# A change to a kernel

A Trainium2 kernel in Tile. Each change is traced through the code before it is run; then its result is given, and at the end why.

## The inputs

From the reference program:

~~~python
D_MODEL = 1024
BATCH = 1
SEQ = 256
DEPTH = 2
D_MIX = D_MODEL
SB_WIDTH = D_MIX // 2
CONV_WIDTH = D_MIX - SB_WIDTH
SB_HEAD_DIM = 64
SB_HEADS = SB_WIDTH // SB_HEAD_DIM
CONV_K = 3
Q_BLOCK = 128
D_FF = 7 * D_MODEL // 2
N_EXPERTS = 8
TOP_K = 2
D_PLE = 256
N_DENSE = (DEPTH + 1) // 2
N_MOE = DEPTH // 2
D_IN_PROJ = 3 * SB_WIDTH + 3 * CONV_WIDTH
EPS = 1e-6
kernel_name = "hybrid_stickbreak_shortconv_moe_ple"
_drawn_inputs = setup_inputs
def setup_inputs(seed: int = 0) -> dict:
    key = jax.random.key(seed)
    ks = jax.random.split(key, 24)
    def nrm(k, shape, scale):
        return jax.random.normal(k, shape, jnp.float32) * scale
    def gain(k, shape):
        return 1.0 + 0.02 * jax.random.normal(k, shape, jnp.float32)
    return {
        "x": nrm(ks[0], (BATCH, SEQ, D_MODEL), 1.0),
        "p": nrm(ks[1], (DEPTH, BATCH, SEQ, D_PLE), 1.0),
        "mix_norm_g": gain(ks[2], (DEPTH, D_MODEL)),
        "w_in": nrm(ks[3], (DEPTH, D_MODEL, D_IN_PROJ), D_MODEL ** -0.5),
        "q_norm_g": gain(ks[4], (DEPTH, SB_HEAD_DIM)),
        "k_norm_g": gain(ks[5], (DEPTH, SB_HEAD_DIM)),
        "conv_w": nrm(ks[6], (DEPTH, CONV_K, CONV_WIDTH), CONV_K ** -0.5),
        "conv_b": nrm(ks[7], (DEPTH, CONV_WIDTH), 0.02),
        "attn_out_g": gain(ks[8], (DEPTH, SB_WIDTH)),
        "conv_out_g": gain(ks[9], (DEPTH, CONV_WIDTH)),
        "w_o": nrm(ks[10], (DEPTH, D_MIX, D_MODEL), D_MIX ** -0.5),
        "ffn_norm_g": gain(ks[11], (DEPTH, D_MODEL)),
        "dense_w1": nrm(ks[12], (N_DENSE, D_MODEL, D_FF), D_MODEL ** -0.5),
        "dense_w3": nrm(ks[13], (N_DENSE, D_MODEL, D_FF), D_MODEL ** -0.5),
        "dense_w2": nrm(ks[14], (N_DENSE, D_FF, D_MODEL), D_FF ** -0.5),
        "router_w": nrm(ks[15], (N_MOE, D_MODEL, N_EXPERTS), D_MODEL ** -0.5),
        "moe_w1": nrm(ks[16], (N_MOE, N_EXPERTS, D_MODEL, D_FF), D_MODEL ** -0.5),
        "moe_w3": nrm(ks[17], (N_MOE, N_EXPERTS, D_MODEL, D_FF), D_MODEL ** -0.5),
        "moe_w2": nrm(ks[18], (N_MOE, N_EXPERTS, D_FF, D_MODEL), D_FF ** -0.5),
        "ple_norm_g": gain(ks[19], (DEPTH, D_MODEL)),
        "ple_gate_w": nrm(ks[20], (DEPTH, D_MODEL, D_MODEL), D_MODEL ** -0.5),
        "ple_proj_w": nrm(ks[21], (DEPTH, D_PLE, D_MODEL), D_PLE ** -0.5),
    }
def setup_inputs(seed=0):
    import zlib
    import numpy as np
    out = dict(_drawn_inputs(seed))
    spreads = {}
    factors = {'q_norm_g': 3.925,
     'k_norm_g': 7.594,
     'attn_out_g': 2.98,
     'conv_out_g': 2.71,
     'ple_norm_g': 29.512,
     'ffn_norm_g': 3.111}
    for name, (base, spread) in spreads.items():
        noise = np.random.default_rng([zlib.crc32(name.encode()), seed]).standard_normal(out[name].shape)
        drawn = base * np.exp(spread * noise) if base else spread * noise
        out[name] = __import__('jax').numpy.asarray(drawn.astype(out[name].dtype))
    for name, factor in factors.items():
        out[name] = (out[name] * factor).astype(out[name].dtype)
    return out
~~~

## The kernel

This version passes the check below. Parts that the changes do not touch are left out, as marked.

~~~python
from contextlib import ExitStack
import concourse.bass as bass
import concourse.tile as tile
from concourse import mybir
from concourse._compat import with_exitstack
F32 = mybir.dt.float32
BF16 = mybir.dt.bfloat16
F32R = mybir.dt.float32r
I32 = mybir.dt.int32
AF = mybir.ActivationFunctionType
ALU = mybir.AluOpType
AX = mybir.AxisListType
PSUM = bass.MemoryType.PSUM
P = 128
D = 1024
S = 256
NT = S // P
KD = D // P
NE = 8
NH = 8
DH = 64
NB = 7
PART = 1024
NPART = 5
LOADS = (9, 14)
EMB = 2
EPS = 1e-6
G_MIX, G_FFN, G_PLE = 0, 16, 32
G_ATT, G_CONV = 48, 56
C_W, C_B = 64, 88
G_Q, G_K = 96, 98
ROUTER = 100
NPAR = 164
C_ID, C_LT, C_IOTA, C_E = 0, 128, 256, 384
NCONST = 448
@with_exitstack
def trunk(ctx: ExitStack, tc: tile.TileContext, a, out):
    nc = tc.nc
    pool = lambda name, bufs=1, **k: ctx.enter_context(tc.tile_pool(name=name, bufs=bufs, **k))
    const = pool("const")
    state = pool("state")
    rawp = pool("rawp", 14)
    wp = pool("wp", NPART)
    xp = pool("xp", 1)
    small = pool("small", 2)
    junkp = pool("junkp", 1)
    acc = pool("acc", 4, space=PSUM)
    mm = pool("mm", 2, space=PSUM)
    tp = pool("tp", 2, space=PSUM)
    tc.keep_in_program_order(nc.scalar.preload_act_table_set("natural_log_exp_and_others"))
    par = const.tile([P, NPAR], F32, name="par")
    nc.sync.dma_start(par, a["par"])
    cst = const.tile([P, NCONST], F32, name="cst")
    ident = cst[:, C_ID:C_ID + P]
    lt = cst[:, C_LT:C_LT + P]
    iota = cst[:, C_IOTA:C_IOTA + P]
    elow = cst[:, C_E:C_E + 64].rearrange("p (e f) -> p e f", f=NE)
    mhalf = const.tile([P, 8], F32, name="mhalf")
    nc.vector.memset(mhalf, -0.5)
    gtr = const.tile([P, P], F32R, name="gtr")
    onesr = const.tile([P, P], F32R, name="onesr")
    one1 = const.tile([P, 1], F32, name="one1")
    nc.vector.memset(one1, 1.0)
    gqk = const.tile([P, 2], F32, name="gqk")
    nc.vector.scalar_tensor_tensor(gqk, par[:, G_Q:G_Q + 2], 0.125, par[:, G_K:G_K + 2],
                                   op0=ALU.mult, op1=ALU.mult)
    h = [state.tile([P, D], F32, name=f"h{t}") for t in range(NT)]
    def load(src, w=2048, n=1):
        raw = rawp.tile([P, w], F32, tag="raw", name="raw")
        for i in range(n):
            cs = slice(i * w // n, (i + 1) * w // n)
            nc.sync.dma_start(raw[:, cs], src[:, cs])
        return raw
    def split(raw, w=PART, pieces=1, eng=nc.vector):
        wh = wp.tile([P, w], F32R, tag="wh", name="wh")
        wl = wp.tile([P, w], F32R, tag="wl", name="wl")
        n = w // pieces
        for i in range(pieces):
            cs = slice(i * n, (i + 1) * n)
            nc.scalar.copy(wh[:, cs], raw[:, cs])
            eng.tensor_sub(wl[:, cs], raw[:, cs], wh[:, cs].bitcast(F32))
        return wh, wl
    def emb(l):
        return [(a["pT"][l].rearrange("p k s -> p (k s)"), S), (a["w_p"][l], D)]
    plan = []
    for l in range(2):
        plan += [(a["w_in"][l, j, hf], 512 if j < 3 else S) for j in range(6) for hf in range(2)]
        plan += [(a["w_o"][l, n, i], 512) for i in range(2) for n in range(2)]
        for e in range(1 if l == 0 else NE):
            up = [a[n] if l == 0 else a[n][e] for n in (("d_w1", "d_w3") if l == 0 else ("m_w1", "m_w3"))]
            dn = a["d_w2"] if l == 0 else a["m_w2"][e]
            plan += [[(w[b, hf], 512) for w in up for hf in range(2)] + [(dn[b, hf], D) for hf in range(2)]
                     + (emb(l) if (l, e, b) in ((0, 0, NB - 2), (1, NE - 1, EMB - 1)) else [])
                     for b in range(NB)]
        plan += [(a["w_g"][l, n, hf], 512) for n in range(2) for hf in range(2)]
    flat = []
    late = []
    for i, x in enumerate(plan):
        if isinstance(x, list):
            flat += x[:4] + late
            late = x[4:]
            if i + 1 == len(plan) or not isinstance(plan[i + 1], list):
                flat += late
                late = []
        else:
            flat.append(x)
    plan = flat
    parts = [(x, c) for x in plan for c in range(-(-x[0].shape[-1] // PART))]
    ready = []
    raws = {}
    used = [0]
    pieces = [2]
    ahead = [NPART]
    def loads(upto):
        for i in range(len(ready), min(upto, len(parts))):
            (src, n), c = parts[i]
            if i not in raws:
                w = src.shape[-1]
                raw = load(src, w, 2 if i < 4 else 1)
                for j in range(-(-w // PART)):
                    raws[i + j] = raw[:, j * PART:min(w, (j + 1) * PART)]
    def prepare(upto, eng=nc.vector):
        loads(upto)
        while len(ready) < min(upto, len(parts)):
            i = len(ready)
            n = parts[i][0][1]
            raw = raws.pop(i)
            ready.append([x.rearrange("p (k n) -> p k n", n=n) for x in split(raw, raw.shape[-1], pieces[0], eng)])
    def weights(src=None, n=None, once=False, keep=0):
        if src is not None:
            width = src.shape[-1]
            raw = load(src, width)
            pw = min(width, PART)
            p = [[x.rearrange("p (k n) -> p k n", n=n) for x in split(raw[:, c:c + pw], pw)]
                 for c in range(0, width, pw)]
        else:
            (src, n), _ = parts[used[0]]
            i0, m = used[0], -(-src.shape[-1] // PART)
            used[0] += m
            prepare(max(i0 + m, i0 + ahead[0] - keep))
            p = ready[i0:i0 + m]
            ready[i0:i0 + m] = [None] * m
        kp = p[0][0].shape[1]
        seen = set()
        def at(k):
            c = k // kp
            if once and c not in seen:
                seen.add(c)
                if c:
                    prepare(i0 + c + ahead[0])
            return [x[:, k % kp, :] for x in p[c]]
        return at
    def mm3(ps, lh, ll, rh, rl, start, stop):
        nc.tensor.matmul(ps, ll, rh, start=start, stop=False)
        nc.tensor.matmul(ps, lh, rl, start=False, stop=False)
        nc.tensor.matmul(ps, lh, rh, start=False, stop=stop)
    def rstd(dst, ss, n):
        ms = small.tile(list(ss.shape), F32, tag="ms", name="ms")
        nc.vector.tensor_scalar(ms, ss, 1.0 / n, EPS, op0=ALU.mult, op1=ALU.add)
        nc.gpsimd.tensor_tensor(dst, ms, mhalf[:, 0:ss.shape[-1]], op=ALU.pow)
    class TokenRstd:
        def __init__(self, src=None):
            self.src = src or h
            self.ss = small.tile([P, 2, NT], F32, tag="ss", name="ss")
            self.r = None
        def part(self, n):
            for t in range(NT):
                junk = junkp.tile([P, 512], BF16, tag="junk", name="junk")
                nc.scalar.activation(junk, self.src[t][:, n * 512:(n + 1) * 512], AF.Square,
                                     accum_out=self.ss[:, n, t:t + 1])
        def done(self):
            nc.vector.tensor_add(self.ss[:, 0, :], self.ss[:, 0, :], self.ss[:, 1, :])
            self.r = small.tile([P, NT], F32, tag="r", name="r")
            rstd(self.r, self.ss[:, 0, :], D)
    def scaled_split(dh, dl, src, g):
        nc.scalar.activation(dh, src, AF.Identity, scale=g)
        nc.vector.scalar_tensor_tensor(dl, src, g, dh.bitcast(F32), op0=ALU.mult, op1=ALU.subtract)
    def x_tiles(raw=False):
        return [rawp.tile([P, KD, S], F32R, tag="raw", name=n) if raw else xp.tile([P, KD, S], F32R, tag=n, name=n)
                for n in ("xh", "xl")]
    class Transposed:
        def __init__(self, g0, other=(mm, "mm"), raw=False, src=None):
            self.g0, self.other, self.src = g0, other, src or h
            self.h, self.l = x_tiles(raw)
            self.rs = TokenRstd(self.src)
        def step(self, k):
            pts = []
            for kk, (pl, tag) in enumerate(((tp, "t"), self.other)):
                pts.append(pl.tile([P, 512], F32, tag=tag, name="pt"))
                for t in range(NT):
                    nc.tensor.transpose(pts[kk][:, t * P:(t + 1) * P],
                                        self.src[t][:, (k + kk) * P:(k + kk + 1) * P], ident)
            for kk in range(2):
                scaled_split(self.h[:, k + kk, :], self.l[:, k + kk, :], pts[kk][:, 0:S],
                             par[:, self.g0 + k + kk:self.g0 + k + kk + 1])
        def rest(self):
            self.step(4)
            self.step(6)
            if ahead[0] < NPART:
                ahead[0] = NPART
                prepare(used[0] - 2 + NPART)
            self.rs.part(0)
            self.rs.part(1)
            self.rs.done()
    def run(chunks, between=()):
        between = dict(between)
        for i, c in enumerate(chunks):
            c()
            for f in between.get(i, ()):
                f()
    def gemm_tokens(xh, xl, k0s, pss, done, srcs=None, first=False, final=False):
        chunks = []
        held = {}
        def chunk(i, t, ks=range(4)):
            if t == 0 and 0 in ks:
                held[i] = weights(*((srcs[i], 512) if srcs is not None else ()))
            if i == 0 and t == 0 and 0 in ks:
                held["ps"] = pss()
            ts = slice(t * P, (t + 1) * P)
            for k in ks:
                kk = k0s[i] + k
                mm3(held["ps"][t], xh[:, kk, ts], xl[:, kk, ts], *held[i](k),
                    start=(i == 0 and k == 0), stop=(i == len(k0s) - 1 and k == 3))
            if i == len(k0s) - 1 and 3 in ks:
                done(t, held["ps"][t])
        def halves(i, t):
            if i == 0:
                held["c"] = [held["ps"][t], *pss(1)]
            for c in range(2):
                cs = slice(c * S, (c + 1) * S)
                ps = held["c"][c][:, 0:S]
                for k in range(4):
                    kk = k0s[i] + k
                    mm3(ps, xh[:, kk, t * P:(t + 1) * P], xl[:, kk, t * P:(t + 1) * P], *[x[:, cs] for x in held[i](k)],
                        start=(i == 0 and k == 0), stop=(i == len(k0s) - 1 and k == 3))
                if i == len(k0s) - 1:
                    done(t, [ps, ps], (c,))
        def both(i):
            for k in range(4):
                for t in range(NT):
                    chunk(i, t, (k,))
        for i in range(len(k0s)):
            if i == 0 and first:
                chunks += [lambda: both(0), lambda: None]
                continue
# ... lines 246 to 249 left out
    def banks(name, pl=acc, tag="acc"):
        return lambda n=NT: [pl.tile([P, 512], F32, tag=tag, name=name) for _ in range(n)]
    def mixer(l, xt, after):
        with tc.tile_pool(name="att", bufs=2) as ap, tc.tile_pool(name="att1", bufs=1) as a1:
            if l == 0:
                xh, xl = x_tiles()
                rs = TokenRstd()
                xsq = rawp.tile([P, KD, S], F32, tag="raw", name="xsq")
                raw = rawp.tile([P, 4, 512], F32, tag="raw", name="raw")
                xr = rawp.tile([P, KD, S], F32, tag="raw", name="xr")
                ready.extend([wp.tile([P, 2, 512], F32R, tag=n, name=n) for n in ("wh", "wl")] for _ in range(2))
                src = plan[0][0].rearrange("p (k n) -> p k n", n=512)
                for k in range(4):
                    nc.sync.dma_start(xr[:, k, :], a["xT"][:, k, :])
# ... lines 264 to 277 left out
            qk = rawp.tile([P, 2, 4, S], F32, tag="raw", name="qk")
            qT, kT = qk[:, 0], qk[:, 1]
            vg = {}
            def v_g():
                if not vg:
                    t = rawp.tile([P, 2, 1024], F32, tag="raw", name="vg")
                    vg["v"] = t[:, 0].rearrange("p (t d) -> p t d", t=NT)
                    vg["g"] = t[:, 1].rearrange("p (c s) -> p c s", c=4)
                return vg["v"], vg["g"]
            qn = rawp.tile([P, 2 * NT, 512], F32, tag="raw", name="qn")
            def tokens_in():
                pq = tp.tile([P, 512], F32, tag="t", name="pq")
                for t in range(NT):
                    nc.tensor.matmul(pq[:, t:t + 1], xsq[:, 0, t * P:(t + 1) * P], one1, start=True, stop=True)
                rs.r = small.tile([P, NT], F32, tag="r", name="r")
                rstd(rs.r, pq[:, 0:NT], D)
                nc.sync.dma_start(cst, a["cst"])
            def consts():
                gt = rawp.tile([P, P], F32, tag="raw", name="gt")
                nc.sync.dma_start(gt, a["gt"])
                nc.gpsimd.tensor_copy(gtr, gt)
                nc.gpsimd.tensor_copy(onesr, one1.broadcast_to([P, P]))
            def load_h():
                for t in range(NT):
                    nc.sync.dma_start(h[t], a["x"][t])
            def qkv_done(j):
                def done(t, ps):
# ... lines 305 to 310 left out
                    s8 = small.tile([P, NH], F32, tag="s8", name="s8")
                    nc.vector.reduce_sum(s8, n.rearrange("p (a d) -> p a d", d=DH), axis=AX.X)
                    r8 = small.tile([P, NH], F32, tag="r8", name="r8")
# ... lines 314 to 319 left out
            def head_T(j, t):
                def go():
                    pt = tp.tile([P, 512], F32, tag="t", name="pt")
                    n = qn[:, j * NT + t, :]
                    for c in range(4):
                        nc.tensor.transpose(pt[:, c * P:(c + 1) * P], n[:, c * P:(c + 1) * P], ident)
                    pv = pt.rearrange("p (c q) -> p c q", q=P)
                    if j == 0:
                        nc.vector.tensor_copy(qT[:, :, t * P:(t + 1) * P], pv)
                    else:
                        nc.scalar.activation(kT[:, :, t * P:(t + 1) * P], pv, AF.Identity, scale=gqk[:, l:l + 1])
                return go
            rbc = a1.tile([P, S], F32, tag="rbc", name="rbc")
            r2bc = a1.tile([P, S], F32, tag="r2bc", name="r2bc")
            def spread():
                rb = a1.tile([P, NT, P], F32, tag="bs", name="rb")
                prb = tp.tile([P, 512], F32, tag="t", name="prb")
                for t in range(NT):
                    nc.vector.tensor_scalar(rb[:, t, :], onesr.bitcast(F32), rs.r[:, t:t + 1], None, op0=ALU.mult)
                    nc.tensor.matmul(prb[:, t * P:(t + 1) * P], rb[:, t, :], ident, start=True, stop=True)
                nc.scalar.copy(rbc, prb[:, 0:S])
                nc.scalar.activation(r2bc, prb[:, 0:S], AF.Square)
            mh, ml = x_tiles(True)
            sqs = [a1.tile([P, S], F32, tag=f"sqs{i}", name="sqs") for i in range(2)]
            def mixed(i, k, src):
                gcol = (G_ATT, G_CONV)[i] + l * 4 + k
                scaled_split(mh[:, i * 4 + k, :], ml[:, i * 4 + k, :], src, par[:, gcol:gcol + 1])
                if k == 0:
                    nc.scalar.activation(sqs[i], src, AF.Square)
                else:
                    sq = ap.tile([P, S], F32, tag="sqk", name="sqk", bufs=1)
                    nc.scalar.activation(sq, src, AF.Square)
                    nc.gpsimd.tensor_add(sqs[i], sqs[i], sq)
            mask = lt.rearrange("p (o q) -> p o q", o=1).broadcast_to([P, 2, P])
            hd = {}
            def two(i):
                return [(i + j, slice(j * DH, (j + 1) * DH)) for j in range(2)]
            def scores(i):
                zs = [acc.tile([P, 512], F32, tag="acc", name="z") for _ in range(2)]
# ... lines 359 to 363 left out
                tt = [ap.tile([P, 384], F32, tag="tt", name="tt", bufs=6) for _ in range(2)]
                for j in range(2):
# ... lines 366 to 368 left out
                    sp = ap.tile([P, 3, P], F32, tag="sp", name="sp", bufs=2)
# ... lines 370 to 372 left out
                    sph = ap.tile([P, 3, P], F32R, tag="sph", name="sph")
                    nc.scalar.copy(sph, sp)
                    spl = ap.tile([P, 3, P], F32R, tag="spl", name="spl")
# ... lines 376 to 378 left out
            def weigh(i):
                sph, spl, lb = hd[i]
                later = acc.tile([P, 512], F32, tag="acc", name="later")
# ... lines 382 to 391 left out
            def values(i):
                v = vg["v"]
                po = tp.tile([P, 512], F32, tag="t", name="po")
                w = [hd.pop(j) for j, _ in two(i)]
                for j, hs in two(i):
                    nc.tensor.matmul(po[hs, 0:S], v[:, 0, j * DH:(j + 1) * DH],
                                     w[j - i].rearrange("p c q -> p (c q)")[:, 0:S], start=True, stop=False)
                for j, hs in two(i):
                    nc.tensor.matmul(po[hs, P:S], v[:, 1, j * DH:(j + 1) * DH], w[j - i][:, 2, :],
                                     start=False, stop=True)
                mixed(0, i // 2, po[:, 0:S])
            held = {}
            def conv_chunk(j, c):
                if c % 2 == 0:
                    held["w"] = weights()
                ps = mm.tile([P, 512], F32, tag="mm", name="pu")
# ... lines 408 to 417 left out
                else:
                    bs = a1.tile([P, S], F32, tag="bs", name="bs")
                    nc.vector.tensor_mul(bs, ps[:, 0:S], rbc)
                    cv = ap.tile([P, S], F32, tag="cv", name="cv")
# ... lines 422 to 433 left out
            for j in range(3):
                cs = gemm_tokens(xh, xl, (0, 4), banks("pj"), qkv_done(j), first=(l == 0 and j == 0))
                chunks += cs
            for j in range(3):
# ... lines 438 to 455 left out
            if l:
                put(8, lambda: tc.keep_in_program_order(
                    nc.scalar.preload_act_table_set("natural_log_exp_and_others")))
            run(chunks, between)
            rm = [None, None]
            wait = []
            def part_rstd(i):
                pss_ = tp.tile([P, 512], F32, tag="t", name="pss")
                for t in range(NT):
                    nc.tensor.matmul(pss_[:, t:t + 1], sqs[i][:, t * P:(t + 1) * P], one1,
                                     start=True, stop=True)
                rm[i] = small.tile([P, NT], F32, tag=f"rm{i}", name="rm")
                rstd(rm[i], pss_[:, 0:NT], 512)
                while wait:
                    wait.pop(0)()
            def out_done(i, n):
                def done(t, ps):
                    def add():
                        hn = h[t][:, n * 512:(n + 1) * 512]
                        nc.vector.scalar_tensor_tensor(hn, ps, rm[i][:, t:t + 1], hn, op0=ALU.mult, op1=ALU.add)
                    if rm[i] is None:
                        wait.append(add)
                    else:
                        add()
                return done
# ... lines 481 to 493 left out
    def hidden_T(m, fp):
        pt = tp.tile([P, 512], F32, tag="t", name="pt")
        for c in range(4):
            nc.tensor.transpose(pt[:, c * P:(c + 1) * P], m[:, c * P:(c + 1) * P], ident)
        th = fp.tile([P, 4, P], F32R, tag="th", name="th")
        tl = fp.tile([P, 4, P], F32R, tag="tl", name="tl")
        pv = pt.rearrange("p (c q) -> p c q", q=P)
        nc.scalar.copy(th, pv)
        nc.vector.tensor_sub(tl, pv, th.bitcast(F32))
        return th, tl
    def dense(l, xt, fill, nxt):
        with tc.tile_pool(name="ffn", bufs=4) as fp:
            xh, xl = xt.h, xt.l
            accs = [[None] * 2 for _ in range(NT)]
            def down_part(b, hf, hts, w, n, t):
                if accs[t][n] is None:
                    accs[t][n] = acc.tile([P, 512], F32, tag="acc", name="y")
                th, tl = hts[t]
                for c in range(2):
                    mm3(accs[t][n], th[:, hf * 2 + c, :], tl[:, hf * 2 + c, :],
                        *[x[:, n * 512:(n + 1) * 512] for x in w(c)],
                        start=(b == 0 and hf == 0 and c == 0),
                        stop=(b == NB - 1 and hf == 1 and c == 1))
            def down(b, hf, hts):
                w = weights()
                for n in range(2):
                    for t in range(NT):
                        down_part(b, hf, hts, w, n, t)
            prev = None
            for b in range(NB):
                ss = {}
                ms = {}
                def gate_done(t, ps):
                    ss[t] = fp.tile([P, 512], F32, tag="s", name="s", bufs=2)
                    nc.scalar.activation(ss[t], ps, AF.Silu, scale=xt.rs.r[:, t:t + 1])
                def up_done(t, ps):
                    ms[t] = fp.tile([P, 512], F32, tag="m", name="m", bufs=2)
                    nc.vector.scalar_tensor_tensor(ms[t], ps, xt.rs.r[:, t:t + 1], ss[t],
                                                   op0=ALU.mult, op1=ALU.mult)
                c1 = gemm_tokens(xh, xl, (0, 4), banks("p1", mm, "mm"), gate_done)
                c3 = gemm_tokens(xh, xl, (0, 4), banks("p3", mm, "mm"), up_done)
                between = {}
                if b == 0:
                    between[0] = [xt.rest]
                elif b == 1:
                    between[0] = [lambda ms=first: prev.extend(hidden_T(ms[t], fp) for t in range(NT))]
                run(c1 + c3, between)
                if b == 0:
                    first, prev = ms, []
                    continue
                down(b - 1, 0, prev)
                hts = [hidden_T(ms[0], fp)]
                down(b - 1, 1, prev)
                if b == NB - 1:
                    fill[0]()
                hts.append(hidden_T(ms[1], fp))
                prev = hts
            for f in fill[1:]:
                f()
            w = [weights(), weights()]
            x = None
            for n in range(2):
                for t in range(NT):
                    for hf in range(2):
                        down_part(NB - 1, hf, prev, w[hf], n, t)
                    if n == 1:
                        if x is None:
# ... lines 561 to 566 left out
    class Parts:
        def __init__(self):
            self.x = {}
        def half(self, n):
            if n not in self.x:
                self.x[n] = rawp.tile([P, 2, NT, 512], F32R, tag="raw", name="hx")
        def part(self, n, t):
            self.half(n)
            hh, hl = self.x[n][:, 0, t, :], self.x[n][:, 1, t, :]
            hn = h[t][:, n * 512:(n + 1) * 512]
            nc.scalar.copy(hh, hn)
            nc.vector.tensor_sub(hl, hn, hh.bitcast(F32))
        def block(self, k, t):
            return [self.x[k // 4][:, i, t, k % 4 * P:(k % 4 + 1) * P] for i in (1, 0)]
    class Route:
        def __init__(self, l):
            self.l = l
            self.rs = TokenRstd()
            self.split = Parts()
            self.split.half(0)
            self.split.half(1)
            self.hT = xp.tile([P, KD, S], F32, tag="xh", name="hT")
            self.lg = [mm.tile([P, 512], F32, tag="mm", name="plg") for _ in range(NT)]
            self.rg = const.tile([P, KD, NE], F32, tag="rg", name="rg")
            nc.vector.tensor_mul(self.rg, par[:, ROUTER:ROUTER + 64].rearrange("p (k e) -> p k e", e=NE),
                                 par[:, G_FFN + l * 8:G_FFN + l * 8 + 8]
                                 .rearrange("p (k o) -> p k o", o=1).broadcast_to([P, KD, NE]))
            self.bits = const.tile([P, 2, P], BF16, tag="bits", name="bits")
            nc.vector.tensor_copy(self.bits[:, 0, :], lt)
            nc.vector.tensor_copy(self.bits[:, 1, :], onesr.bitcast(F32))
        def half(self, n, t):
            pt = tp.tile([P, 4, P], F32, tag="t", name="pt")
            for k in range(4):
                nc.tensor.transpose(pt[:, k, :], h[t][:, (n * 4 + k) * P:(n * 4 + k + 1) * P], ident)
            ts = slice(t * P, (t + 1) * P)
            if t == 0:
                nc.scalar.copy(self.hT[:, n * 4:n * 4 + 4, ts], pt)
            else:
                nc.vector.tensor_copy(self.hT[:, n * 4:n * 4 + 4, ts], pt)
        def step(self, k):
            self.half(0, k // 2)
        def logits(self, n, t):
            for k in range(n * 4, n * 4 + 4):
                nc.tensor.matmul(self.lg[t][:, 0:NE], self.hT[:, k, t * P:(t + 1) * P], self.rg[:, k, :],
                                 start=(k == 0), stop=(k == KD - 1))
        def choose(self, mp, rp):
            self.mp, self.rp = mp, rp
            sh4 = [P, NT, NE, NE]
            lg = rp.tile([P, NT, NE], F32, tag="lg", name="lg")
            nc.scalar.copy(lg[:, 0, :], self.lg[0][:, 0:NE])
            nc.vector.tensor_copy(lg[:, 1, :], self.lg[1][:, 0:NE])
            own = lg.rearrange("p t (e o) -> p t e o", o=1).broadcast_to(sh4)
            oth = lg.rearrange("p t (o f) -> p t o f", o=1).broadcast_to(sh4)
            big = rp.tile(sh4, F32, tag="big", name="big")
            eq = rp.tile(sh4, F32, tag="eq", name="eq")
            nc.vector.tensor_tensor(eq, oth, own, op=ALU.is_equal)
            nc.vector.tensor_tensor(big, oth, own, op=ALU.is_gt)
            eqf = eq.rearrange("p t e f -> p t (e f)")
            nc.vector.tensor_mul(eqf, eqf, cst[:, C_E:C_E + 64].rearrange("p (o x) -> p o x", o=1)
                                 .broadcast_to([P, NT, 64]))
            nc.vector.tensor_add(big, big, eq)
            rank = rp.tile([P, NT, NE], F32, tag="rank", name="rank")
            nc.vector.reduce_sum(rank, big, axis=AX.X)
            sel = mp.tile([P, NT, NE], F32, tag="sel", name="sel")
            selb = rp.tile([P, NT, NE], BF16, tag="selb", name="selb")
            nc.vector.tensor_single_scalar(selb, rank, 1.5, op=ALU.is_lt)
            nc.vector.tensor_single_scalar(sel, rank, 1.5, op=ALU.is_lt)
            pp = tp.tile([P, 512], F32, tag="t", name="ppos")
            ltb, oneb = self.bits[:, 0, :], self.bits[:, 1, :]
            nc.tensor.matmul(pp[:, 0:8], ltb, selb[:, 0, :], start=True, stop=True)
            nc.tensor.matmul(pp[:, 8:16], ltb, selb[:, 1, :], start=True, stop=False)
            nc.tensor.matmul(pp[:, 8:16], oneb, selb[:, 0, :], start=False, stop=True)
            nc.tensor.matmul(pp[:, 16:24], oneb, selb[:, 0, :], start=True, stop=False)
            nc.tensor.matmul(pp[:, 16:24], oneb, selb[:, 1, :], start=False, stop=True)
            pos = mp.tile([P, NT, NE], F32, tag="pos", name="pos")
            nc.vector.tensor_copy(pos.rearrange("p t e -> p (t e)"), pp[:, 0:16])
            self.sel, self.pos, self.lgs, self.cnts = sel, pos, lg, pp
        def counts(self):
            cmax = self.rp.tile([P, 1], F32, tag="cmax", name="cmax")
            nc.vector.reduce_max(cmax, self.cnts[:, 16:24], axis=AX.X)
            self.cnt = self.mp.tile([P, 1], I32, tag="cnt", name="cnt")
            nc.vector.tensor_copy(self.cnt, cmax)
        def gates(self):
            mp, rp, r, lg = self.mp, self.rp, self.rs.r, self.lgs
            bc = lambda c: c.rearrange("p (t o) -> p t o", o=1).broadcast_to([P, NT, NE])
            self.r = mp.tile([P, NT], F32, tag="rk", name="rk")
            nc.vector.tensor_copy(self.r, r)
            nc.vector.tensor_mul(lg, lg, bc(r))
            top = rp.tile([P, NT], F32, tag="top", name="top")
            nc.vector.reduce_max(top, lg, axis=AX.X)
            gate = mp.tile([P, NT, NE], F32, tag="gate", name="gate")
            nc.vector.tensor_sub(gate, lg, bc(top))
            nc.scalar.activation(gate, gate, AF.Exp)
            nc.vector.tensor_mul(gate, gate, self.sel)
            den = rp.tile([P, NT], F32, tag="den", name="den")
            nc.vector.reduce_sum(den, gate, axis=AX.X)
            nc.vector.reciprocal(den, den)
            nc.vector.tensor_mul(gate, gate, bc(den))
            self.gate = gate
    class Gather:
        def __init__(self, rt, pos, es, mp, parts, raw):
            self.rt, self.n, self.mp, self.parts = rt, len(es), mp, parts
            self.sl = mp.tile([P, NT, self.n, P], F32R, tag="sl", name="sl")
            for t in range(NT):
                for i, e in enumerate(es):
                    nc.vector.tensor_scalar(self.sl[:, t, i, :], iota, pos[:, t, e], rt.sel[:, t, e],
                                            op0=ALU.is_equal, op1=ALU.mult)
            self.h, self.l = x_tiles(raw)
        def step(self, k, pl=tp, tag="t", apart=False):
            w = self.n * P
            pts = []
            for kk in range(2):
                if apart or not pts:
                    pt = pl.tile([P, 512], F32, tag=tag, name="pg")
                pts.append(pt[:, 0:w] if apart else pt[:, kk * S:kk * S + w])
                i = 0
                for t in range(NT):
                    for src in self.parts.block(k + kk, t):
                        nc.tensor.matmul(pts[kk], src,
                                         self.sl[:, t, :, :].rearrange("p i s -> p (i s)"),
                                         start=(i == 0), stop=(i == 2 * NT - 1))
                        i += 1
            for kk in range(2):
                gc = G_FFN + self.rt.l * 8 + k + kk
                scaled_split(self.h[:, k + kk, 0:w], self.l[:, k + kk, 0:w], pts[kk],
                             par[:, gc:gc + 1])
        def slots(self, i):
            pt = tp.tile([P, 512], F32, tag="t", name="psl")
            sl = [self.sl[:, t, i, :].bitcast(F32) for t in range(NT)]
            for t in range(NT):
                nc.tensor.transpose(pt[:, t * P:(t + 1) * P], sl[t], ident)
            for t in range(NT):
                nc.tensor.matmul(pt[:, S:S + 1], sl[t], self.rt.r[:, t:t + 1], start=(t == 0), stop=(t == NT - 1))
            slT = self.mp.tile([P, S], F32R, tag="slT", name="slT")
            rk = self.mp.tile([P, 1], F32, tag="rslot", name="rslot")
            nc.scalar.copy(rk, pt[:, S:S + 1])
            nc.scalar.copy(slT, pt[:, 0:S])
            return slT, rk
    def expert_up(ws, b, g, i, rk, fp):
        ts = slice(i * P, (i + 1) * P)
        st = {}
        def chunk(j, hf):
            if hf == 0:
                st[j] = mm.tile([P, 512], F32, tag="mm", name="pe")
# ... lines 711 to 715 left out
            if hf == 1:
                if j == 0:
                    st["s"] = fp.tile([P, 512], F32, tag="s", name="s")
                    nc.scalar.activation(st["s"], st[0], AF.Silu, scale=rk())
                else:
                    st["m"] = fp.tile([P, 512], F32, tag="m", name="m")
                    nc.vector.scalar_tensor_tensor(st["m"], st[1], rk(), st["s"], op0=ALU.mult, op1=ALU.mult)
        return [lambda j=j, hf=hf: chunk(j, hf) for j in range(2) for hf in range(2)], st
    def expert_down(w2, b, ht, ys):
        st = []
        def chunk(hf):
            if hf == 0:
                st.extend(ht())
            if b == 0 and hf == 0:
                ys.extend(acc.tile([P, 512], F32, tag="acc", name="y") for _ in range(2))
            th, tl = st
            w = weights(w2(b, hf), D) if w2 else weights(once=True)
            for c in range(2):
                for n in range(2):
                    mm3(ys[n], th[:, hf * 2 + c, :], tl[:, hf * 2 + c, :],
                        *[x[:, n * 512:(n + 1) * 512] for x in w(c)],
                        start=(b == 0 and hf == 0 and c == 0), stop=(b == NB - 1 and hf == 1 and c == 1))
        return [lambda: chunk(0), lambda: chunk(1)]
    def y_split(ys, y, n):
        if not y:
            t = rawp.tile([P, 2, D], F32R, tag="raw", name="y")
            y.extend((t[:, 0], t[:, 1]))
        ns = slice(n * 512, (n + 1) * 512)
        nc.scalar.copy(y[0][:, ns], ys[n])
        nc.vector.tensor_sub(y[1][:, ns], ys[n], y[0][:, ns].bitcast(F32))
    def combine(hin, hout, y, slT, gcol, n, pl=tp, tag="t", late=None):
        ns = slice(n * 512, (n + 1) * 512)
        for t in range(NT):
            pc = pl.tile([P, 512], F32, tag=tag, name="pc")
            nc.tensor.matmul(pc, slT[:, t * P:(t + 1) * P], y[1][:, ns], start=True, stop=False)
            nc.tensor.matmul(pc, slT[:, t * P:(t + 1) * P], y[0][:, ns], start=False, stop=True)
            add = (lambda t=t, pc=pc: nc.vector.scalar_tensor_tensor(
                hout[t][:, ns], pc, gcol(t), hin[t][:, ns], op0=ALU.mult, op1=ALU.add))
            if late is None:
                add()
            else:
                late.append(add)
    class Moe:
        def __init__(self, rt, m1, mp):
            self.rt, self.m1, self.mp, self.out = rt, m1, mp, None
        def pair(self, p, parts):
            return Gather(self.rt, self.rt.pos, [slice(e, e + 1) for e in (2 * p, 2 * p + 1)], self.mp,
                          parts, p % 2 == 1)
        def route(self):
            mp, rt = self.mp, self.rt
            n = len(ready)
            rt.logits(0, 0)
            rt.logits(0, 1)
            rt.rs.part(0)
            prepare(n + 1)
            rt.half(1, 0)
            rt.half(1, 1)
            rt.logits(1, 0)
            rt.logits(1, 1)
            rt.split.part(1, 0)
            rt.split.part(1, 1)
            loads(n + 2 * LOADS[1])
            rt.choose(self.m1, self.m1)
            g = self.pair(0, rt.split)
            rt.counts()
            rt.rs.part(1)
            rt.rs.done()
            prepare(n + 2)
            for i, k in enumerate(range(0, KD, 2)):
                g.step(k, *((acc, "acc") if i % 2 else (tp, "t")), apart=True)
            rt.gates()
            return g
        def main(self, first, fill):
            mp, rt = self.mp, self.rt
            col = lambda e: slice(e, e + 1)
            g = {0: first}
            sT = {}
            ys = {e: [] for e in range(NE)}
            yp = {e: [] for e in range(NE)}
            ht = None
            split = None
            def back(e, n, **where):
                if self.out is None:
                    t = rawp.tile([P, NT, D], F32, tag="raw", name="hout")
                    self.out = [t[:, 0], t[:, 1]]
                combine(self.out if e else h, self.out, yp[e], sT[e][0], lambda t: rt.gate[:, t, col(e)], n, **where)
            for e in range(NE):
                for b in range(NB):
                    up, st = expert_up(None, b, g[e // 2], e % 2, lambda: sT[e][1], mp)
                    pe_, pb = (e, b - 1) if b else (e - 1, NB - 1)
                    dn = expert_down(None, pb, lambda: ht, ys[pe_]) if pe_ >= 0 else ()
                    up[0]()
                    more = e % 2 == 1 and e < NE - 1
                    if more and b == 4:
                        split = Parts()
                        split.part(0, 0)
                        split.part(0, 1)
                    if more and b == 5:
                        split.part(1, 0)
                        split.part(1, 1)
                    if (e, b) == (0, 1):
                        ht = hidden_T(ht, mp)
                    if b == 0:
                        sT[e] = g[e // 2].slots(e % 2)
                    up[1]()
                    if b == 1 and e:
                        back(e - 1, 0)
                    up[2]()
                    if b == 1 and e:
                        back(e - 1, 1)
                    up[3]()
                    if more:
                        if b == 4:
                            g[e // 2 + 1] = self.pair(e // 2 + 1, split)
                        elif b > 4:
                            g[e // 2 + 1].step((b - 5) * 4)
                            g[e // 2 + 1].step((b - 5) * 4 + 2)
                    if dn:
                        dn[0]()
                    ht = hidden_T(st["m"], mp) if dn else st["m"]
                    if dn:
                        dn[1]()
                        if (e, b) == (NE - 1, EMB):
                            for f in fill:
                                f()
                        if pb == NB - 1:
                            y_split(ys[pe_], yp[pe_], 0)
                            y_split(ys[pe_], yp[pe_], 1)
            e = NE - 1
            ahead[0] = 1
            def down(w, hf, n):
                for c in range(2):
                    mm3(ys[e][n], ht[0][:, hf * 2 + c, :], ht[1][:, hf * 2 + c, :],
                        *[x[:, n * 512:(n + 1) * 512] for x in w(c)], start=False, stop=(hf == 1 and c == 1))
            w = weights()
            down(w, 0, 0)
            down(w, 0, 1)
            w = weights()
            prepare(used[0] + 1)
            for n in range(2):
                down(w, 1, n)
                y_split(ys[e], yp[e], n)
            prepare(used[0] + 2, nc.gpsimd)
            late = []
            back(e, 0)
            back(e, 1, pl=acc, tag="acc", late=late)
            return late
        def over(self):
            rt, mp = self.rt, self.mp
            pos2 = self.m1.tile([P, NT, NE], F32, tag="pos2", name="pos2")
            nc.vector.tensor_single_scalar(pos2, rt.pos, float(-P), op=ALU.add)
            split = Parts()
            for n in range(2):
                for t in range(NT):
                    split.part(n, t)
            with tc.For_i(0, NE, 1) as e:
                ce = bass.ds(e, 1)
                g = Gather(rt, pos2, [ce], mp, split, False)
                for k in range(0, KD, 2):
                    g.step(k)
                slT, rk = g.slots(0)
                ys, y = [], []
                w = lambda name: (lambda b, hf: a[name][ce, b, hf].rearrange("o p n -> (o p) n"))
                for b in range(NB):
                    up, st = expert_up([w("m_w1"), w("m_w3")], b, g, 0, lambda: rk, mp)
                    run(up)
                    ht = hidden_T(st["m"], mp)
                    run(expert_down(w("m_w2"), b, lambda: ht, ys))
                for n in range(2):
                    y_split(ys, y, n)
                    combine(self.out, self.out, y, slT, lambda t: rt.gate[:, t, ce], n)
    def embedding(srcs=None):
        st = {}
        def go(t, n):
            if not st:
                st["pp"] = rawp.tile([P, NT, D], F32, tag="raw", name="pp")
                st["p"], st["w"] = [weights(*x) for x in srcs] if srcs else (weights(), weights(keep=1))
            ts = slice(t * P, (t + 1) * P)
            ns = slice(n * 512, (n + 1) * 512)
            ps = mm.tile([P, 512], F32, tag="mm", name="ppp")
            for k in range(2):
                mm3(ps, *[x[:, ts] for x in st["p"](k)], *[x[:, ns] for x in st["w"](k)],
                    start=(k == 0), stop=(k == 1))
            nc.scalar.copy(st["pp"][:, t, ns], ps)
        return [lambda t=t, n=n: go(t, n) for t in range(NT) for n in range(2)], lambda: st["pp"]
    def gated_embedding(l, pp, xt, p2, nxt=None, src=None):
        def done(n):
            def f(t, ps, part=range(2)):
                for c in part:
                    cs = slice(n * 512 + c * S, n * 512 + (c + 1) * S)
                    sg = p2.tile([P, S], F32, tag="sm"[c], name="sg")
                    src_ = ps[c] if isinstance(ps, list) else ps[:, c * S:(c + 1) * S]
                    nc.scalar.activation(sg, src_, AF.Sigmoid, scale=xt.rs.r[:, t:t + 1])
                    nc.vector.tensor_mul(sg, sg, pp()[:, t, cs])
                    if l == 0:
                        nc.vector.tensor_add(h[t][:, cs], h[t][:, cs], sg)
                    else:
                        nc.vector.tensor_add(sg, sg, xt.src[t][:, cs])
                        nc.sync.dma_start(out[t][:, cs], sg)
            return f
        c = []
        for n in range(2):
            c += gemm_tokens(xt.h, xt.l, (0, 4), banks("pgate"), done(n),
                             None if src is None else [src[n, 0], src[n, 1]], final=(l == 1 and n == 1))
        between = {0: [xt.rest]}
        res = {}
        if nxt is not None:
            def make():
                res["x"] = nxt()
                res["x"].step(0)
            between[6] = [make, lambda: res["x"].step(2)]
        run(c, between)
        return res.get("x")
    with tc.manual_schedule(engines={mybir.EngineType.PE}):
        ffn = mixer(0, None, lambda: Transposed(G_FFN, (acc, "acc")))
        prep, pp = embedding()
        xt = dense(0, ffn, prep, lambda: Transposed(G_PLE, raw=True))
        with tc.tile_pool(name="ple2", bufs=2) as p2:
            mix = gated_embedding(0, pp, xt, p2, lambda: Transposed(G_MIX + 8))
        rt = mixer(1, mix, lambda: Route(1))
        rt.split.part(0, 0)
        rt.split.part(0, 1)
        with tc.tile_pool(name="moe1", bufs=1) as m1, tc.tile_pool(name="moe2", bufs=2) as mp:
            prep, pp = embedding()
            moe = Moe(rt, m1, mp)
            pieces[0] = 1
            def last(pp, src=None, late=()):
                xt = Transposed(G_PLE + 8, src=moe.out)
                xt.step(0)
                xt.step(2)
                for f in late:
                    f()
                gated_embedding(1, pp, xt, mp, None, src)
            with tc.manual_schedule(engines={mybir.EngineType.Activation, mybir.EngineType.DVE}):
                loads(len(ready) + 2 * LOADS[0])
                late = moe.main(moe.route(), prep)
                ahead[0] = 3
                last(pp, late=late)
            n = nc.values_load(rt.cnt[0:1, 0:1], min_val=0, max_val=S)
            with tc.If(n > P):
                moe.over()
                prep, pp = embedding(emb(1))
                run(prep)
                last(pp, a["w_g"][1])
def _layout(inp):
    import numpy as np
    f = {k: np.asarray(v) for k, v in inp.items()}
    c = np.ascontiguousarray
    def rows(w, kb, nb):
        lead = w.shape[:-2]
        k, n = w.shape[-2:]
        w = w.reshape(*lead, k // (kb * P), kb, P, n // nb, nb)
        i = len(lead)
        w = w.transpose(*range(i), i + 3, i, i + 2, i + 1, i + 4)
        return c(w.reshape(*lead, n // nb, k // (kb * P), P, kb * nb))
    def down(w):
        lead = w.shape[:-2]
        w = w.reshape(*lead, NB, 2, 2, P, D)
        i = len(lead)
        return c(w.transpose(*range(i), i, i + 1, i + 3, i + 2, i + 4).reshape(*lead, NB, 2, P, 2 * D))
    w_in = np.empty((2, 6, 2, P, 2048), np.float32)
    w_in[:, 0:3] = rows(f["w_in"][:, :, 0:1536], 4, 512)
    w_in[:, 3:6] = rows(f["w_in"][:, :, 1536:], 8, 256).reshape(2, 3, 2, P, 2048)
    par = np.empty((P, NPAR), np.float32)
    col = lambda g, n: g.reshape(2, n, P).transpose(2, 0, 1).reshape(P, 2 * n)
    par[:, G_MIX:G_MIX + 16] = col(f["mix_norm_g"], 8)
    par[:, G_FFN:G_FFN + 16] = col(f["ffn_norm_g"], 8)
    par[:, G_PLE:G_PLE + 16] = col(f["ple_norm_g"], 8)
    par[:, G_ATT:G_ATT + 8] = col(f["attn_out_g"], 4)
    par[:, G_CONV:G_CONV + 8] = col(f["conv_out_g"], 4)
    par[:, C_W:C_W + 24] = f["conv_w"].reshape(2, 3, 4, P).transpose(3, 0, 1, 2).reshape(P, 24)
    par[:, C_B:C_B + 8] = col(f["conv_b"], 4)
    par[:, G_Q:G_Q + 2] = np.concatenate([f["q_norm_g"], f["q_norm_g"]], 1).T
    par[:, G_K:G_K + 2] = np.concatenate([f["k_norm_g"], f["k_norm_g"]], 1).T
    par[:, ROUTER:ROUTER + 64] = f["router_w"][0].reshape(8, P, NE).transpose(1, 0, 2).reshape(P, 64)
    i = np.arange(P)
    cst = np.zeros((P, NCONST), np.float32)
    cst[:, C_ID:C_ID + P] = i[:, None] == i[None]
    cst[:, C_LT:C_LT + P] = i[:, None] < i[None]
    cst[:, C_IOTA:C_IOTA + P] = i[None]
    e = np.arange(NE)
    cst[:, C_E:C_E + 64] = (e[None, :] < e[:, None]).reshape(1, 64)
    return {
# ... lines 999 to 1015 left out
def kernel(**inputs):
# ... lines 1017 to 1021 left out
    aps = {n: nc.dram_tensor(n, v.shape, mybir.dt.from_np(v.dtype), kind="ExternalInput").ap()
           for n, v in arrays.items()}
    out = nc.dram_tensor("out", (NT, P, D), F32, kind="ExternalOutput").ap()
# ... lines 1025 to 1029 left out
~~~

## The check

Each version is built for the chip and then run in the instruction-level simulator with its race detector on. The run must end, and the outputs must be finite and agree with the reference within bounds. A version can fail by a data race, a semaphore race, a deadlock, NaN or inf, wrong values, a read of memory that it has not written, or a refusal by the build. The simulator fills memory that was never written with NaN and refuses most reads of bytes that still belong to an earlier tile. Tile gives a tile its slot at its first write; tiles of one tag take their slots in the order in which the code first writes them, while other ready work may be reordered; a deadlock over slots is found when the kernel is built.

## Change 1, to the kernel above

~~~diff
--- before.py
+++ after.py
@@ -23,7 +23,6 @@
 PART = 1024
 NPART = 5
 LOADS = (9, 14)
-EMB = 2
 EPS = 1e-6
 G_MIX, G_FFN, G_PLE = 0, 16, 32
 G_ATT, G_CONV = 48, 56
@@ -86,11 +85,12 @@
     for l in range(2):
         plan += [(a["w_in"][l, j, hf], 512 if j < 3 else S) for j in range(6) for hf in range(2)]
         plan += [(a["w_o"][l, n, i], 512) for i in range(2) for n in range(2)]
+        plan += emb(l) if l else []
         for e in range(1 if l == 0 else NE):
             up = [a[n] if l == 0 else a[n][e] for n in (("d_w1", "d_w3") if l == 0 else ("m_w1", "m_w3"))]
             dn = a["d_w2"] if l == 0 else a["m_w2"][e]
             plan += [[(w[b, hf], 512) for w in up for hf in range(2)] + [(dn[b, hf], D) for hf in range(2)]
-                     + (emb(l) if (l, e, b) in ((0, 0, NB - 2), (1, NE - 1, EMB - 1)) else [])
+                     + (emb(l) if (l, b) == (0, NB - 2) else [])
                      for b in range(NB)]
         plan += [(a["w_g"][l, n, hf], 512) for n in range(2) for hf in range(2)]
     flat = []
@@ -609,7 +609,7 @@
             for k in range(n * 4, n * 4 + 4):
                 nc.tensor.matmul(self.lg[t][:, 0:NE], self.hT[:, k, t * P:(t + 1) * P], self.rg[:, k, :],
                                  start=(k == 0), stop=(k == KD - 1))
-        def choose(self, mp, rp):
+        def choose(self, mp, rp, fill):
             self.mp, self.rp = mp, rp
             sh4 = [P, NT, NE, NE]
             lg = rp.tile([P, NT, NE], F32, tag="lg", name="lg")
@@ -631,6 +631,7 @@
             selb = rp.tile([P, NT, NE], BF16, tag="selb", name="selb")
             nc.vector.tensor_single_scalar(selb, rank, 1.5, op=ALU.is_lt)
             nc.vector.tensor_single_scalar(sel, rank, 1.5, op=ALU.is_lt)
+            fill()
             pp = tp.tile([P, 512], F32, tag="t", name="ppos")
             ltb, oneb = self.bits[:, 0, :], self.bits[:, 1, :]
             nc.tensor.matmul(pp[:, 0:8], ltb, selb[:, 0, :], start=True, stop=True)
@@ -761,7 +762,7 @@
         def pair(self, p, parts):
             return Gather(self.rt, self.rt.pos, [slice(e, e + 1) for e in (2 * p, 2 * p + 1)], self.mp,
                           parts, p % 2 == 1)
-        def route(self):
+        def route(self, fill):
             mp, rt = self.mp, self.rt
             n = len(ready)
             rt.logits(0, 0)
@@ -770,12 +771,14 @@
             prepare(n + 1)
             rt.half(1, 0)
             rt.half(1, 1)
+            fill[0]()
             rt.logits(1, 0)
             rt.logits(1, 1)
             rt.split.part(1, 0)
             rt.split.part(1, 1)
             loads(n + 2 * LOADS[1])
-            rt.choose(self.m1, self.m1)
+            rt.choose(self.m1, self.m1, lambda: run(fill[1:3]))
+            fill[3]()
             g = self.pair(0, rt.split)
             rt.counts()
             rt.rs.part(1)
@@ -785,7 +788,7 @@
                 g.step(k, *((acc, "acc") if i % 2 else (tp, "t")), apart=True)
             rt.gates()
             return g
-        def main(self, first, fill):
+        def main(self, first):
             mp, rt = self.mp, self.rt
             col = lambda e: slice(e, e + 1)
             g = {0: first}
@@ -835,9 +838,6 @@
                     ht = hidden_T(st["m"], mp) if dn else st["m"]
                     if dn:
                         dn[1]()
-                        if (e, b) == (NE - 1, EMB):
-                            for f in fill:
-                                f()
                         if pb == NB - 1:
                             y_split(ys[pe_], yp[pe_], 0)
                             y_split(ys[pe_], yp[pe_], 1)
@@ -948,7 +948,7 @@
                 gated_embedding(1, pp, xt, mp, None, src)
             with tc.manual_schedule(engines={mybir.EngineType.Activation, mybir.EngineType.DVE}):
                 loads(len(ready) + 2 * LOADS[0])
-                late = moe.main(moe.route(), prep)
+                late = moe.main(moe.route(prep))
                 ahead[0] = 3
                 last(pp, late=late)
             n = nc.values_load(rt.cnt[0:1, 0:1], min_val=0, max_val=S)
~~~

### Trace

1. The diff in order, without judgement.
 - `EMB` is removed.
 - Plan: for l = 1, `emb(1)` (`pT` 512 wide, `w_p` 2048 wide) moves to just after the `w_o` entries. The layer 0 condition becomes `(l, b) == (0, NB - 2)`.
 - `choose` takes `fill` and calls it after `sel`, before `ppos` (pool `tp`, tag "t").
 - `route` takes the list `fill`. `fill[0]()` runs after `rt.half(1, 1)` and before `rt.logits(1, 0)`. `fill[1:3]` run inside `choose`, and `fill[3]` after it.
 - `main` loses `fill` and its call at `(NE - 1, EMB)`.
 - The call site becomes `moe.main(moe.route(prep))`. Buffers touched: PSUM tag "mm", `rawp` tag "raw" (`pp`), and the `wh`/`wl` ring.

2. Names. Is anything still reading `EMB`? Both of its printed uses are removed by the diff. `prep, pp = embedding()` returns four lambdas in the order (t,n) = (0,0), (0,1), (1,0), (1,1), so indices 0, 1:3 and 3 cover each exactly once. `run(fill[1:3])` uses the default `between=()`, and `dict(())` is legal. `choose` has one printed caller, and it passes three arguments. No name is missing.

3. Plan against consumption. Does `weights()` in `fill[0]` take the right entries? Consumption runs along `parts` through `used[0]`. The four `w_o` entries of layer 1 belong to `mixer(1, ...)`, whose tail is partly left out; the plan places emb(1) right after them. `fill[0]` then takes `pT` (512/1024 rounds up to 1 part) and `w_p` (2 parts). The first expert's `weights()` comes later, in `main`. For layer 0 the tuple test had e = 0 only, and e ranges over one value there, so that entry is unchanged. The old layer 1 entry is gone, and after the last expert `w_g` follows, as `last` expects. The order agrees on both sides.

4. Are the layer 1 additions flattened properly? `plan += emb(l)` adds tuples, not a list element, so `flat.append(x)` takes each. The preceding entries are tuples too, so `late` is empty there. This is sound.

5. Operands of `go`: `mm3` on F32R weights into a [P,512] F32 bank, K = 2 blocks, start at k = 0 and stop at k = 1. It is the same instruction set as before the move, and `nc.scalar.copy(st["pp"][:, t, ns], ps)` reads PSUM on ScalarE, which is permitted. The output is one 2 KiB bank, the limit the Trainium skill's page "PSUM — Partial Sum Buffer" gives for one matmul output.

6. PSUM slots. `mm = pool("mm", 2, space=PSUM)`: two slots under tag "mm". With `acc` 4 and `tp` 2, the total is 8 banks, which is all there are per partition. Who holds "mm" at the moment of `fill[0]`?
 - `Route.__init__`: `self.lg = [mm.tile([P, 512], F32, tag="mm", name="plg") for _ in range(NT)]`, two tiles.
 - The slot is given at the first write. `route` begins with `rt.logits(0, 0)`, which writes `lg[0]` (k = 0..3, `start=(k == 0)`), and `rt.logits(0, 1)`, which writes `lg[1]`. Both slots are now taken.
 - Next accesses of `lg[0]`: `rt.logits(1, 0)` (k = 4..7, stop at k = 7), and the read `nc.scalar.copy(lg[:, 0, :], self.lg[0][:, 0:NE])` in `choose`. Of `lg[1]`: `rt.logits(1, 1)` and `nc.vector.tensor_copy(lg[:, 1, :], self.lg[1][:, 0:NE])`.
 A tile's release depends on all its accessors, so neither slot is free before those reads in `choose`.

7. Does `fill[0]` need an "mm" slot? `go(0, 0)` runs `ps = mm.tile([P, 512], F32, tag="mm", name="ppp")` and then `mm3(ps, ...)`, whose first `nc.tensor.matmul(ps, ll, rh, start=True, ...)` is the first write. That is the third live tile of a tag with two slots. It has to wait until `lg[0]` or `lg[1]` is released.

8. Could the PE pass over it to the logits? The whole block stands under `with tc.manual_schedule(engines={mybir.EngineType.PE}):`, so TensorE instructions keep the code's order. PE order from the new line on: the transposes of `half(1, 1)`, the `ppp` matmuls, `logits(1, 0)`, `logits(1, 1)`. In a cycle:
 - the `ppp` matmul waits for a release of `lg[0]` or `lg[1]`;
 - that release waits for the copies in `choose`;
 - those copies read what `logits(1, 0)` and `logits(1, 1)` write;
 - those matmuls stand behind the `ppp` matmul on PE.
 Nothing in the printed code breaks the ring. Matmuls start and complete in program order, as the Trainium skill's page "TensorE: Matmul & The Clock Gate" states, so the hardware queue gives no way round either.

9. Could the slots be free for another reason? `lg` might have been first written elsewhere, or the first half might be done before. `Route.step` only calls `half(0, ...)`, which writes `tp` tiles and `hT`; no printed line reads `lg` before `choose`. The early "mm" users of mixer 1 (`conv_chunk`, partly left out) come and go before `route`. Since both `lg` halves come from the same two tiles with `start` at k = 0 and `stop` at k = 7, there is no early hand-over. The ring stands whatever those unseen lines do.

10. The other three calls. `fill[1:3]` run after the two `lg` copies in `choose`, and ScalarE and VectorE are manual there, with the copies earlier in code order. "mm" slots are then free, so these calls close. `fill[3]` likewise waits only for a `pp` copy of an earlier `ppp`. Only `fill[0]` is misplaced with respect to the two slots.

11. The raw ring. `pp` (tag "raw", 14 slots) now lives from `route` to the last layer, and `loads(n + 2 * LOADS[1])` asks for 28 parts ahead, of which `pT` takes one part instead of two. Whether 14 slots still suffice depends on live tiles partly in left-out lines; this stays open and ranks behind step 8, which the PE meets earlier.

12. Forecast. Step 8 is certain on every schedule allowed, since PE order is fixed by the code and the tag has two slots. It should appear at build time as a slot cycle, before any value is computed. The possible raw ring pressure is only a second candidate, of the same kind.

Verdict before the run: it deadlocks (chance of passing: 3 in 100).

### Result

The version deadlocked.

~~~text
DeadlockException: Deadlock detected!
Tile ppp_4828 (needed by I-4829, InstMatmult from kernel.py::154) is waiting for a slot of tag 'mm' of pool 'mm' (bufs=2); all of that tag's slots are held by plg_4702, plg_4703.
If the tiles on a line above must be live at the same time, raise bufs= for their tag or give some of them another tag.
  line 1025, in kernel: with tile.TileContext(nc) as tc:
~~~

## Trying a fix

Step 8 found this ring. The message's `ppp_4828` is the bank of `fill[0]()`; `plg_4702` and `plg_4703` are the two `self.lg` tiles holding tag 'mm', bufs=2. The repair must give the early product a bank outside 'mm', with `pp` still written before the larger `loads`.

~~~diff
--- before.py
+++ after.py
@@ -885,5 +885,5 @@
                     y_split(ys, y, n)
                     combine(self.out, self.out, y, slT, lambda t: rt.gate[:, t, ce], n)
-    def embedding(srcs=None):
+    def embedding(srcs=None, pl=mm, tag="mm"):
         st = {}
         def go(t, n):
@@ -893,5 +893,5 @@
             ts = slice(t * P, (t + 1) * P)
             ns = slice(n * 512, (n + 1) * 512)
-            ps = mm.tile([P, 512], F32, tag="mm", name="ppp")
+            ps = pl.tile([P, 512], F32, tag=tag, name="ppp")
             for k in range(2):
                 mm3(ps, *[x[:, ts] for x in st["p"](k)], *[x[:, ns] for x in st["w"](k)],
@@ -937,5 +937,5 @@
         rt.split.part(0, 1)
         with tc.tile_pool(name="moe1", bufs=1) as m1, tc.tile_pool(name="moe2", bufs=2) as mp:
-            prep, pp = embedding()
+            prep, pp = embedding(pl=acc, tag="acc")
             moe = Moe(rt, m1, mp)
             pieces[0] = 1
~~~

The four `acc` banks should be free once the layer 1 `w_o` sums are added to `h`, which `half(1, t)` reads. The other `embedding` calls keep 'mm'; in layer 0 `dense` fills `acc`. The PSUM total stays at 8. The main risk is the raw ring: about nine weight tiles, two split halves and `pp` make 12 of 14 before the larger `loads`, whose last tiles wait for the split halves, which the gather releases. Left-out mixer lines leave some doubt. Chance of passing: 86 in 100.

The patched version passed the check.

The pass confirms that the four "acc" slots serve all four calls and that the "raw" ring closes; the patched version was not run on a chip. The three hunks were tested together. The patch cures the fault and keeps every move of the change; the products now share "acc" with `g.step`. "The repair must give" a bank outside 'mm' is too strong: `fill[0]()` after the copies in `choose`, with the larger `loads` behind the fills, is another place, untried. The forecast's `acc` and raw counts partly guessed at left-out mixer lines.

## Why change 1 failed

The rule comes from the code and the message: a slot is held until the last access of its tile, and an engine kept in program order cannot pass a write that waits for a slot.

In the kernel before the change the `ppp` lines of layer 1 ran at `(NE - 1, EMB)`, long after `choose` had read both `plg` tiles.

On a chip. The build stops while the instructions are being ordered, so no program exists and nothing reaches a chip.

On a chip. The build stops while the instructions are being ordered, so no program exists and nothing reaches a chip.

The trace in hindsight. Step 8 decided it, on the counts of steps 6 and 7, and these hold. Step 9 touched partly left-out lines (`conv_chunk`) but did not rest its finding on them.

Step 11 left open whether 14 "raw" slots suffice with `pp` living from `route` onward. The patched version keeps that same `pp` and the same `loads`, so its pass settles the doubt for this check. Its remark that `pT` is among the 28 parts ahead is likely wrong: `n = len(ready)` is taken after the mixer, whose `weights()` calls prepare up to `ahead[0]` parts, so `pT` is likely in `ready` by then. That rests on left-out mixer lines and does not touch the verdict.

To carry over. When work that first writes a tile is moved on an engine kept in program order, count the tiles of its tag that are already written at the new place and whose last access is still to come. If they fill the tag's slots and the release of every one of them depends on later instructions of that same engine, the build finds a cycle.
